# A change to a kernel

A Trainium2 kernel in Tile. Each change is traced through the code before it is run; then its result is given, and at the end why.

## The inputs

From the reference program:

~~~python
D_MODEL = 1024
BATCH = 1
SEQ = 256
DEPTH = 1
N_HEADS_ATTN = 8
HEAD_DIM = 64
ATTN_WIDTH = N_HEADS_ATTN * HEAD_DIM
MOBA_BLOCK = 256
MOBA_TOPK = 3
Q_CHUNK = 32
ROPE_THETA = 500000.0
ROT_DIM = HEAD_DIM // 4
CONV_WIDTH = 512
CONV_K = 3
N_BRANCH = 2
IN_COLS = 3 * ATTN_WIDTH + 3 * CONV_WIDTH + N_BRANCH * D_MODEL
N_GROUPS = 4
EXPERTS_PER_GROUP = 8
N_EXPERTS = N_GROUPS * EXPERTS_PER_GROUP
TOPK_IN_GROUP = 2
D_EXPERT = 512
MOE_BLOCK = 128
N_MOD = 6
EPS = 1e-6
PLE_DIM = 256
HG_HEADS = 4
HG_DK = 128
HG_DV = 128
HG_KW = HG_HEADS * HG_DK
HG_VW = HG_HEADS * HG_DV
HG_CHUNK = 64
FOX_HEADS = 8
FOX_DH = 64
FOX_W = FOX_HEADS * FOX_DH
FOX_BLOCK = 128
D_FF = ((-(-8 * D_MODEL // 3) + 255) // 256) * 256
OFF_HG_Q = 0
OFF_HG_F = OFF_HG_Q + HG_KW
OFF_HG_I = OFF_HG_F + HG_KW
OFF_HG_G = OFF_HG_I + HG_VW
OFF_FOX_Q = OFF_HG_G + HG_VW
OFF_FOX_K = OFF_FOX_Q + FOX_W
OFF_FOX_V = OFF_FOX_K + FOX_W
OFF_FOX_F = OFF_FOX_V + FOX_W
OFF_GATE = OFF_FOX_F + FOX_HEADS
def setup_inputs(seed=0):
    out = dict(first_inputs(seed))
    for name, value in second_inputs(seed + 1).items():
        if name != "x":
            out[name + "_2"] = value
    return out
def setup_inputs(seed=0):
    import zlib
    import numpy as np
    out = dict(_drawn_inputs(seed))
    spreads = {}
    factors = {'g_norm1': 4.88,
     'g_norm2': 12.185,
     'g_q': 38.724,
     'g_k': 33.949,
     'conv_b': 37.905,
     'b_rg': 200.0,
     'b_re': 64.0,
     'norm_mix_g_2': 5.412,
     'hg_lb_logits_2': 8.0,
     'hg_onorm_g_2': 31.927,
     'fox_q_norm_g_2': 168.137,
     'fox_k_norm_g_2': 184.277,
     'norm_ffn_g_2': 23.02,
     'norm_ple_g_2': 200.0,
     'p_2': 10.075,
     'w_ple_gate_2': 21.269,
     'w_ple_proj_2': 10.056,
     'fox_f_bias_2': 7.11}
    for name, (base, spread) in spreads.items():
        noise = np.random.default_rng([zlib.crc32(name.encode()), seed]).standard_normal(out[name].shape)
        drawn = base * np.exp(spread * noise) if base else spread * noise
        out[name] = __import__('jax').numpy.asarray(drawn.astype(out[name].dtype))
    for name, factor in factors.items():
        out[name] = (out[name] * factor).astype(out[name].dtype)
    return out
~~~

## The kernel

This version passes the check below. Parts that the changes do not touch are left out, as marked.

~~~python
from contextlib import ExitStack
import numpy as np
import concourse.bass as bass
import concourse.tile as tile
from concourse import mybir
F32 = mybir.dt.float32
F32R = mybir.dt.float32r
BF16 = mybir.dt.bfloat16
I32 = mybir.dt.int32
AF = mybir.ActivationFunctionType
OP = mybir.AluOpType
AX = mybir.AxisListType
PSUM = bass.MemoryType.PSUM
P = 128
T = 256
D = 1024
NE = 32
CAP = 64
EPS = 1e-6
NEG = -1.0e30
D_FF = 2816
RAW, SPL = 7, 4
RING_KINDS = ["w"] * 4 + ["r"] * RAW + ["s"] * SPL + ["w"] * 2
PLE_AT = 1, 1
RING = len(RING_KINDS)
LN_EXP = "natural_log_exp_and_others"
TABLES = {AF.Ln: LN_EXP, AF.Exp: LN_EXP, AF.Abs: LN_EXP, AF.Sigmoid: "sigmoid_and_others",
          AF.Silu: "silu_and_others"}
INPUTS = [
    "x", "c", "w_ada", "b_ada", "g_norm1", "g_norm2", "w_in", "g_q", "g_k", "conv_w", "conv_b",
    "w_pa", "w_pb", "w_o", "w_rg", "b_rg", "w_re", "b_re", "w1", "w3", "w2", "p_2",
    "norm_mix_g_2", "w_in_2", "hg_lb_logits_2", "hg_onorm_g_2", "fox_f_bias_2",
    "fox_q_norm_g_2", "fox_k_norm_g_2", "w_branch_a_2", "w_branch_b_2", "w_out_2",
    "norm_ffn_g_2", "w_ffn_gate_2", "w_ffn_up_2", "w_ffn_down_2", "norm_ple_g_2",
    "w_ple_gate_2", "w_ple_proj_2",
]
def shape_constants():
    parts, at = [], {}
    def put(name, a):
        a = np.asarray(a, np.float32).reshape(P, -1)
        at[name] = (sum(q.shape[1] for q in parts), a.shape[1])
        parts.append(a)
    i = np.arange(P)
    put("ident", np.eye(P))
    put("every32", (i % 32 == 0).astype(np.float32))
    put("causal", np.where(i[None, :] <= i[:, None], 0.0, NEG))
    put("before", (i[:, None] < i[None, :]).astype(np.float32))
    pos = np.arange(T, dtype=np.float32)
    inv = (np.float32(500000.0) ** (-np.arange(0, 16, 2, dtype=np.float32) / np.float32(16)))
    ang = (pos[:, None] * inv[None, :].astype(np.float32)).astype(np.float32)
    cos, sin = np.cos(ang).reshape(2, P, 8), np.sin(ang).reshape(2, P, 8)
# ... lines 52 to 62 left out
    put("levels", np.tile(lv, (4, 1, 1)))
# ... lines 64 to 68 left out
CONSTS, CONST_AT = shape_constants()
FIRST = sum(CONST_AT["every32"])
class Kernel:
    def __init__(self, ctx, tc, A, out, dbg=None, stop=None):
        self.tc, self.nc, self.A, self.out = tc, tc.nc, A, out
        self.scratch = tc.nc.dram_tensor("scratch", (NE, P, 4), F32, kind="Internal").ap()
        self.dbg = dbg or {}
        self.stop = stop
        pool = lambda name, bufs, **k: ctx.enter_context(tc.tile_pool(name=name, bufs=bufs, **k))
# ... lines 78 to 89 left out
    def raw(self):
        return self.raw_p.tile([P, 2048], F32, tag="raw", name="raw")
    def work(self, name="w", dt=F32):
        return self.wk.tile([P, 1024], dt, tag="wk", name=name)
    def spare(self, name):
        return self.wk.tile([P, 1024], F32, tag="xs", name=name, bufs=2)
    def half(self, name, dt=F32, n=512):
        return self.hf.tile([P, n], dt, tag="hf", name=name)
    def mm(self, dt=F32):
        return self.ps_mm.tile([P, 512], dt, tag="mm", name="mm")
    def pa(self):
        return self.ps_a.tile([P, 512], F32, tag="pa", name="pa")
    def at(self):
        return self.ps_b.tile([P, 512], F32, tag="pb", name="pb")
    def act(self, out, in_, func, **kw):
        nc, tc = self.nc, self.tc
        kept = mybir.DependencyInfo(mybir.DependencyClass.NoSync, mybir.DependencyReason.DATA)
        if TABLES[func] != self.tables:
            self.tables = TABLES[func]
            load = nc.scalar.preload_act_table_set(self.tables)
            if self.last_act is not None:
                tc.add_manual_dep(load.ins, self.last_act, kept, reason="order of activation tables")
            self.last_act = load.ins.name
        i = nc.scalar.activation(out=out, in_=in_, func=func, **kw)
        if self.last_act is not None:
            tc.add_manual_dep(i.ins, self.last_act, kept, reason="order of activation tables")
        self.last_act = i.ins.name
    def small(self, shape, name, bufs=None, dt=F32):
        return self.sm.tile(shape, dt, tag=name, name=name, **({"bufs": bufs} if bufs else {}))
    def c(self, name):
        o, n = CONST_AT[name]
        return self.cst[:, o:o + n]
    def dump(self, name, ap, dst=None):
        if name in self.dbg:
            self.nc.sync.dma_start(dst(self.dbg[name]) if dst else self.dbg[name], ap)
    def load_cols(self, W, c0, nk, ncol):
        return self.load_rows(W, 0, nk, c0, ncol)
    def load_rows(self, W, k0, nk, c0, ncol, ahead=False):
        key = (W.tensor.name, W.offset, k0, nk, c0, ncol)
        if key in self.loaded:
            return self.loaded.pop(key)
        r = self.raw()
        v = r[:, :nk * ncol].rearrange("p (k c) -> p k c", k=nk)
        self.nc.sync.dma_start(
            v, W[k0 * P:(k0 + nk) * P, c0:c0 + ncol].rearrange("(k p) c -> p k c", p=P))
        if ahead:
            self.loaded[key] = v
        return v
    def split_w(self, v):
        nc = self.nc
        a, b = v.shape[1], v.shape[2]
        hi = self.spl_p.tile([P, a, b], F32R, tag="hi", name="hi")
        lo = self.spl_p.tile([P, a, b], F32R, tag="lo", name="lo")
        nc.scalar.activation(out=hi, in_=v, func=AF.Copy)
        nc.vector.tensor_tensor(out=lo, in0=v, in1=hi.bitcast(F32), op=OP.subtract)
        return hi, lo
    def split_x(self, src, hi, lo):
        nc = self.nc
        nc.scalar.activation(out=hi, in_=src, func=AF.Copy)
        nc.vector.tensor_tensor(out=lo, in0=src, in1=hi.bitcast(F32), op=OP.subtract)
    def mm3(self, out, l, r, first, last, skip=False):
        nc = self.nc
        (lh, ll), (rh, rl) = l, r
        kw = {"skip_group_check": True} if skip else {}
        nc.tensor.matmul(out, lh, rh, start=first, stop=False, **kw)
        nc.tensor.matmul(out, lh, rl, start=False, stop=False, **kw)
        nc.tensor.matmul(out, ll, rh, start=False, stop=last, **kw)
    def stat(self, W, cols, xT, nk, consume):
        wide = 2048 // nk
        for c0 in range(cols[0], cols[1], wide):
            v = self.load_cols(W, c0, nk, min(wide, cols[1] - c0))
            for o in range(0, v.shape[2], 256):
                j = (c0 + o - cols[0]) // 256
                yield from self.stat_unit(v[:, :, o:o + 256], xT, nk, lambda ps: consume(j, ps))
    def stat_unit(self, v, xT, nk, consume):
        sub = 1024 // nk
        ps = self.mm()
        parts = {}
        for h in range(2):
            c = h * 128 // sub
            if c not in parts:
                parts[c] = self.split_w(v[:, :, c * sub:(c + 1) * sub])
            hi, lo = parts[c]
            o = (h * 128) % sub
            for k in range(nk):
                self.mm3(ps[:, h * 256:(h + 1) * 256], (hi[:, k, o:o + 128], lo[:, k, o:o + 128]), xT(k),
                         k == 0, k == nk - 1)
            if h == 1:
                consume(ps)
            yield
    def moving(self, W, c0, xT, nk, consume, split=()):
        split = list(split)
        ps = [self.mm(), self.mm()]
        for k0 in range(0, nk, 4):
            v = None if split else self.load_rows(W, k0, 4, c0, 512)
            last = k0 + 4 == nk
            parts = [self.split_w(v[:, s:s + 2, :]) for s in (0, 2)] if last else None
            order = [(t, s) for t in range(2) for s in (0, 2)] if last else [(t, s) for s in (0, 2) for t in range(2)]
            for i, (t, s) in enumerate(order):
                if not last and t == 0:
                    hi, lo = split.pop(0) if v is None else self.split_w(v[:, s:s + 2, :])
                elif last:
                    hi, lo = parts[s // 2]
# ... lines 193 to 199 left out
                if i % 2:
                    yield
    @staticmethod
    def weave(main, side, pace=1.0):
        due = 0.0
        for _ in main:
            due += pace
            while due >= 1.0:
                next(side, None)
                due -= 1.0
        for _ in side:
            pass
    @staticmethod
    def run_all(*gens):
        for g in gens:
            for _ in g:
                pass
# ... lines 217 to 229 left out
    def square_sum(self, ss, t, h, x=None):
        sq = self.half("sq")
        self.nc.scalar.activation(out=sq, in_=(x or self.xres)[t][:, h * 512:(h + 1) * 512], func=AF.Square,
                                  accum_out=ss[:, t, h:h + 1])
    def row_rstd(self, ss):
        s = self.small([P, 2], "rss2")
        self.nc.vector.tensor_tensor(out=s, in0=ss[:, :, 0], in1=ss[:, :, 1], op=OP.add)
        return self.rstd(s, D, [P, 2])
    def sums(self):
        return self.small([P, 2, 2], "rss")
    def operands(self, name="hT"):
        hi = [self.work(name + "h", F32R) for _ in range(2)]
        lo = [self.work(name + "l", F32R) for _ in range(2)]
        def xT(k):
            s = slice((k % 4) * 256, (k % 4) * 256 + 256)
            return hi[k // 4][:, s], lo[k // 4][:, s]
        return xT
# ... lines 247 to 262 left out
    def rstd_rows(self, r, name):
        nc = self.nc
        ps = self.at()
        for t in range(2):
            nc.tensor.matmul(ps[:, t * P:(t + 1) * P], r[:, t:t + 1].to_broadcast([P, P]), self.c("ident"),
                             start=True, stop=True)
        R = self.half(name)[:, 0:T]
        nc.scalar.activation(out=R, in_=ps[:, 0:T], func=AF.Copy)
        return R.unsqueeze(1).to_broadcast([P, 2, T])
    def first_norm(self):
# ... lines 273 to 284 left out
        for q0 in (0, 2):
            turned = []
            for q in (q0, q0 + 1):
# ... lines 288 to 293 left out
                turned.append(ps.rearrange("p (k t) -> p k t", k=2))
            yield
            for q, p3 in enumerate(turned):
                d = self.xnT[q0 // 2][:, 2 * q:2 * q + 2, :]
                if q == 0:
                    nc.vector.tensor_copy(d, p3)
                else:
                    nc.scalar.activation(out=d, in_=p3, func=AF.Copy)
            yield
    def modulate(self, ks, scale, shift, xT):
        nc = self.nc
        for k in ks:
            hi, lo = xT(k)
            x = self.xnT[k // 4][:, k % 4]
            f = self.half("hTf")[:, 0:T]
            nc.scalar.activation(out=hi, in_=x, func=AF.Identity, scale=scale[:, k:k + 1], bias=shift[:, k:k + 1])
            nc.vector.tensor_scalar(out=f, in0=x, scalar1=scale[:, k:k + 1], scalar2=shift[:, k:k + 1],
                                    op0=OP.mult, op1=OP.add)
            nc.vector.tensor_tensor(out=lo, in0=f, in1=hi.bitcast(F32), op=OP.subtract)
    def rows_of(self, name, groups, queue):
        n = sum(g[2] for g in groups)
        vec = self.const.tile([n, P], F32, name=name)
        o = 0
        for label, a, m in groups:
            a = a[0] if len(a.shape) == 3 else a
            queue.dma_start(vec[o:o + m], a.rearrange("a (k p) -> (a k) p", p=P))
            self.vat[label] = name, o, m
            o += m
        return vec
    def to_cols(self, name, vec):
        n = vec.shape[0]
        ps = self.at()
        self.nc.tensor.transpose(ps[:, :n], vec, self.c("ident")[:n, :n])
        self.cols[name] = self.const.tile([P, n], F32, name=name + "c")
        self.nc.vector.tensor_copy(self.cols[name], ps[:, :n])
    def consts(self):
        nc, A = self.nc, self.A
        self.vat, self.cols = {}, {}
        self.cin = self.const.tile([P, 8], F32, name="cin")
        nc.scalar.dma_start(self.cin, A["c"].rearrange("a (p k) -> (a p) k", k=8))
        self.cst = self.const.tile([P, CONSTS.shape[1]], F32, name="cst")
        nc.scalar.dma_start(self.cst[:, 0:FIRST], A["consts"][:, 0:FIRST])
        self.vec1 = self.rows_of("vec1", [("b1", A["b_ada"][:, 0:2048], 16), ("g_norm1", A["g_norm1"], 8)], nc.scalar)
        self.xres = [self.const.tile([P, D], F32, name=f"xres{t}") for t in range(2)]
# ... lines 338 to 340 left out
        sc = self.const.tile([P, 8], F32, name="silu_c")
        self.act(out=sc, in_=self.cin, func=AF.Silu)
        self.cb = self.const.tile([P, 8, 32], F32, name="cb")
        nc.vector.tensor_copy(self.cb, sc.unsqueeze(2).to_broadcast([P, 8, 32]))
    def consts_next(self):
        nc, A = self.nc, self.A
        self.wrt = self.const.tile([P, 8, 64], F32, name="wrt")
        nc.vector.memset(self.wrt, 0.0)
        nc.sync.dma_start(self.cst[:, FIRST:], A["consts"][:, FIRST:])
        self.gqk = self.const.tile([P, 2, 64], F32, name="gqk")
        self.gfx = self.const.tile([P, 2, 64], F32, name="gfx")
        self.gon = self.const.tile([P, 128], F32, name="gon")
        self.brt = self.const.tile([P, 36], F32, name="brt")
        self.fbias = self.const.tile([8, 1], F32, name="fbias")
        def spread(dst, name, n):
            nc.sync.dma_start(dst, A[name].to_broadcast([P, n]))
# ... lines 357 to 370 left out
    def consts_late(self):
        nc = self.nc
        tile_ = lambda name: self.const.tile([P, P], BF16, name=name)
        self.mask, self.identb, self.bef, self.one = (tile_(n) for n in ("maskb", "identb", "bef", "oneb"))
        self.to_cols("vec2", self.vec2)
        self.gn2c = self.col("g_norm2")
        self.lbs = self.lower_bound()
        nc.vector.tensor_scalar(out=self.gfx[:, 0], in0=self.gfx[:, 0], scalar1=0.125, scalar2=None, op0=OP.mult)
        nc.vector.tensor_copy(self.mask, self.c("causal"))
        nc.vector.tensor_copy(self.identb, self.c("ident"))
        nc.vector.tensor_copy(self.bef, self.c("before"))
        nc.vector.memset(self.one, 1.0)
    def col(self, name):
        tile_, o, n = self.vat[name]
        return self.cols[tile_][:, o:o + n]
    def ada_load(self, j):
        w = self.A["w_ada"][0].rearrange("(p k) c -> p k c", k=8)
        out = []
        for half in range(2):
            v = self.raw().rearrange("p (k c) -> p k c", k=4)
            self.nc.sync.dma_start(v, w[:, 4 * half:4 * half + 4, 512 * j:512 * j + 512])
            out.append(v)
        return out
    def ada_product(self, v):
        nc = self.nc
        ps = self.pa()
        for half in range(2):
            for g in range(4):
                nc.tensor.matmul(ps[32 * g:32 * g + 32], self.cb[:, 4 * half + g, :], v[half][:, g, :],
                                 start=half == 0, stop=half == 1, tile_position=(0, 32 * g))
            yield
        row = self.half("adarow")
        nc.vector.tensor_copy(row, ps)
        self.ada_row = row
    def ada_cols(self, j, row, cols):
        nc = self.nc
        ps = self.at()
        for m in range(4):
            nc.tensor.matmul(ps[:, m:m + 1], row[:, m * P:(m + 1) * P], self.c("every32"), start=True, stop=True)
        o = 4 * (j % 6)
        nc.vector.tensor_tensor(out=cols[:, 4 * (j % 2):4 * (j % 2) + 4], in0=ps[:, 0:4],
                                in1=self.col("b1" if j < 4 else "b2")[:, o:o + 4], op=OP.add)
    def ada(self, j, cols=None, rows=None):
        nc = self.nc
        if rows is not None:
            b = self.half("brow")
            nc.gpsimd.dma_start(b, self.A["b_ada"][:, 512 * j:512 * j + 512].to_broadcast([P, 512]))
        self.run_all(self.ada_product(self.ada_load(j)))
        if cols is not None:
            self.ada_cols(j, self.ada_row, cols)
        else:
            ps = self.at()
            nc.tensor.matmul(ps, self.c("every32").to_broadcast([P, P]), self.ada_row, start=True, stop=True)
            nc.vector.tensor_tensor(out=rows[:, 512 * (j % 2):512 * (j % 2) + 512], in0=ps, in1=b, op=OP.add)
    def head_norm(self, ps, gain, dst, rms=None):
        nc = self.nc
        sq = self.half("hsq")
        nc.scalar.activation(out=sq, in_=ps, func=AF.Square, **({} if rms is None else {"scale": rms}))
        ss = self.small([P, 8], "hss")
        nc.vector.tensor_reduce(out=ss, in_=sq.rearrange("p (h d) -> p h d", h=8), axis=AX.X, op=OP.add)
# ... lines 431 to 450 left out
    def att_prep(self, qk, crow=None):
# ... lines 452 to 457 left out
        if crow is None:
            kT = self.work("kT").rearrange("p (h t) -> p h t", h=4)
            key = lambda h: kT[:, h // 2, :]
        else:
            kz = [self.work("kz").rearrange("p (h t) -> p h t", h=4) for _ in range(2)]
            for i, z in enumerate(kz):
# ... lines 464 to 471 left out
        def put(dst, p4, s, z):
            nc.vector.tensor_copy(dst[0:64, 0:4:2, s], p4[0:64, 2 * z:2 * z + 2])
            nc.scalar.activation(out=dst[64:128, 1:4:2, s], in_=p4[64:128, 2 * z:2 * z + 2], func=AF.Copy)
        for t in range(2):
            s = slice(t * P, (t + 1) * P)
            for half in range(2):
# ... lines 478 to 485 left out
                elif crow is None:
                    nc.vector.tensor_copy(kT[:, :, s], p4)
                else:
                    for z in range(2):
                        put(kz[z], p4, s, z)
                yield
    def attention(self, qk, vt, crow=None, ccol=None):
        nc = self.nc
        ident = self.c("ident")
        yield from self.att_prep(qk, crow)
        qz, key = self.att_q, self.att_key
        mx, nb, sm, rs = (self.small([P, 2, 8], n, 2) for n in ("a_mx", "a_nb", "a_sm", "a_rs"))
        units = [(0, range(0, 4)), (0, range(4, 8))] + [(1, range(2 * i, 2 * i + 2)) for i in range(4)]
        def scores(i):
            t, hs = units[i]
            L = P * (t + 1)
            ps = self.pa()
            pv = ps.rearrange("p (h s) -> p h s", h=len(hs))
            for i, h in enumerate(hs):
                o = pv[:, i, :]
                nc.tensor.matmul(o, qz[h // 4][:, h % 4, t * P:(t + 1) * P], key(h)[:, 0:L], start=True, stop=True)
                nc.tensor.matmul(o[:, L - P:L], self.identb, self.mask, start=False, stop=True,
                                 skip_group_check=True)
            return pv
        def softmax(i, pv):
            t, hs = units[i]
            n = len(hs)
            L = P * (t + 1)
            hsl = slice(hs[0], hs[0] + n)
            nc.vector.tensor_reduce(out=mx[:, t, hsl], in_=pv, axis=AX.X, op=OP.max)
            if ccol is None:
                nc.vector.tensor_scalar(out=nb[:, t, hsl], in0=mx[:, t, hsl], scalar1=-0.125, scalar2=None,
                                        op0=OP.mult)
                scale = 0.125
            else:
                cc = ccol[:, t, hsl]
                nc.vector.tensor_tensor(out=mx[:, t, hsl], in0=mx[:, t, hsl], in1=cc, op=OP.add)
# ... lines 523 to 533 left out
        def turn(pr):
            ps = self.at()
            pt = self.half("a_pt")
            for b in range(4):
                nc.tensor.transpose(ps[:, b * P:(b + 1) * P], pr[:, b * P:(b + 1) * P], ident)
            nc.scalar.activation(out=pt, in_=ps, func=AF.Copy)
            return pt
# ... lines 541 to 543 left out
            ps = self.at()
            o = ps[:, 0:n * 64].rearrange("p (j t) -> p j t", j=n // 2)
            for i, h in enumerate(hs):
                e = 64 * (h % 2)
                for k in range(t + 1):
                    c = i * P * (t + 1) + k * P
                    nc.tensor.matmul(o[e:e + 64, i // 2, :], vt[:, k, 64 * h:64 * h + 64], pt[:, c:c + P],
                                     start=k == 0, stop=k == t)
            s = slice(t * P, (t + 1) * P)
            j = hs[0] // 2
            self.split_x(o, self.att_hi[:, j:j + n // 2, s], self.att_lo[:, j:j + n // 2, s])
        sc = scores(0)
        yield
        for i in range(6):
            nx = scores(i + 1) if i < 5 else None
            pr = softmax(i, sc)
            yield
            pt = turn(pr)
            yield
            values(i, pt)
            yield
            sc = nx
    def att_new(self):
        hi = self.work("ath", F32R).rearrange("p (k t) -> p k t", k=4)
        lo = self.work("atl", F32R).rearrange("p (k t) -> p k t", k=4)
        self.att_hi, self.att_lo = hi, lo
        return lambda k: (hi[:, k, :], lo[:, k, :])
    def merge(self, gate, Wa, ya, Wb, yb):
        nc = self.nc
        mh = [self.work("mh", F32R) for _ in range(2)]
        ml = [self.work("ml", F32R) for _ in range(2)]
        wa = wb = None
        for j in range(4):
            sig = [gate(br, j) for br in range(2)]
            if j % 2 == 0:
                wa = self.load_cols(Wa, j * 256, 4, 512)
                wb = self.load_cols(Wb, j * 256, 4, 512)
            o = (j % 2) * 256
            for w, y, s in ((wb, yb, sig[1]), (wa, ya, sig[0])):
                def cons(ps):
                    nc.vector.tensor_tensor(out=s, in0=ps, in1=s, op=OP.mult)
                self.run_all(self.stat_unit(w[:, :, o:o + 256], y, 4, cons))
            nc.vector.tensor_tensor(out=sig[0], in0=sig[0], in1=sig[1], op=OP.add)
            d = slice((j % 2) * 512, (j % 2) * 512 + 512)
            self.split_x(sig[0], mh[j // 2][:, d], ml[j // 2][:, d])
        def xT(k):
            s = slice((k % 4) * 256, (k % 4) * 256 + 256)
            return mh[k // 4][:, s], ml[k // 4][:, s]
        return xT
    def start(self, w_in, sc1, sh1, hT, proj):
        nc = self.nc
        w = {2: self.ada_load(2), 0: self.ada_load(0)}
        v = [self.load_rows(w_in, 0, 4, 512 * i, 512) for i in range(2)]
        for j in (3, 1):
            w[j] = self.ada_load(j)
        for i in range(2):
            self.load_rows(w_in, 4, 4, 512 * i, 512, ahead=True)
        def scale(h, row):
            k = slice(4 * h, 4 * h + 4)
            self.ada_cols(2 + h, row, sc1)
            nc.vector.scalar_tensor_tensor(out=sc1[:, k], in0=sc1[:, k], scalar=1.0, in1=self.col("g_norm1")[:, k],
                                           op0=OP.add, op1=OP.mult)
        self.to_cols("vec1", self.vec1)
        norm = self.first_norm()
        self.run_all(self.ada_product(w[2]))
        scale(0, self.ada_row)
        a = self.ada_product(w[0])
        next(a)
        next(norm)
        next(norm)
        self.run_all(a)
        q = proj(0, [self.split_w(v[0][:, s:s + 2]) for s in (0, 2)])
        self.ada_cols(0, self.ada_row, sh1)
        next(norm)
        self.modulate((0, 1), sc1, sh1, hT)
        next(q)
        self.modulate((2, 3), sc1, sh1, hT)
        next(q)
        next(norm)
        k = proj(1, [self.split_w(v[1][:, s:s + 2]) for s in (0, 2)])
        a, b = self.ada_product(w[3]), self.ada_product(w[1])
        self.run_all(a)
        row = self.ada_row
        self.run_all(b)
        scale(1, row)
        self.ada_cols(1, self.ada_row, sh1)
        self.modulate((4, 5, 6, 7), sc1, sh1, hT)
        for _ in range(2):
            next(k)
        return q, k
    def block1(self):
        nc, A = self.nc, self.A
        w_in = A["w_in"][0]
        col = lambda n: self.const.tile([P, 8], F32, name=n)
# ... lines 638 to 647 left out
        self.consts_late()
        self.run_all(*proj)
        self.run_all(self.moving(w_in, 1024, hT, 8,
                                 lambda t, ps: nc.scalar.activation(out=vt[:, t], in_=ps, func=AF.Copy)))
        for t in range(2):
            self.rope(t, qk[t])
            self.dump("qk1", qk[t], lambda d: d[t])
        ya = self.att_new()
        ybh = self.work("ybh", F32R)
        ybl = self.work("ybl", F32R)
        cv = {}
        def conv(j, ps):
            i, m = divmod(j, 2)
            if i == 0:
                cv["x", m] = self.half("cx")
                nc.scalar.activation(out=cv["x", m], in_=ps, func=AF.Copy)
            elif i == 1:
                u = self.half("cu", n=516).rearrange("p (j t) -> p j t", j=2)
                nc.vector.memset(u[:, :, 0:2], 0.0)
                nc.vector.tensor_tensor(out=u[:, :, 2:258], in0=ps.rearrange("p (j t) -> p j t", j=2),
                                        in1=cv["x", m].rearrange("p (j t) -> p j t", j=2), op=OP.mult)
                y = self.half("cy")
                for jj in range(2):
                    k = 2 * m + jj
                    s = slice(jj * 256, jj * 256 + 256)
                    w = [self.col("conv_w")[:, 4 * q + k:4 * q + k + 1] for q in range(3)]
                    nc.vector.tensor_scalar(out=y[:, s], in0=u[:, jj, 0:256], scalar1=w[0], scalar2=None, op0=OP.mult)
                    for q in (1, 2):
                        nc.vector.scalar_tensor_tensor(out=y[:, s], in0=u[:, jj, q:q + 256], scalar=w[q],
                                                       in1=y[:, s], op0=OP.mult, op1=OP.add)
                cv["y", m] = y
            else:
                y = cv["y", m]
                for jj in range(2):
                    k = 2 * m + jj
                    s = slice(jj * 256, jj * 256 + 256)
                    nc.vector.scalar_tensor_tensor(out=y[:, s], in0=y[:, s],
                                                   scalar=self.col("conv_b")[:, k:k + 1], in1=ps[:, s],
                                                   op0=OP.add, op1=OP.mult)
                d = slice(m * 512, m * 512 + 512)
                self.split_x(y, ybh[:, d], ybl[:, d])
        yb = lambda k: (ybh[:, k * 256:(k + 1) * 256], ybl[:, k * 256:(k + 1) * 256])
        row = {n: self.work(n) for n in ("ga1", "ga2")}
        self.ga2 = row["ga2"]
        conv_at = [(0, 0), (1, 2), (2, 1)]
        ada = [(4, dict(rows=row["ga1"])), (5, dict(rows=row["ga1"])), (6, dict(cols=self.sh2c)),
               (7, dict(cols=self.sh2c)), (8, dict(cols=self.sc2c)), (9, dict(cols=self.sc2c)),
               (10, dict(rows=row["ga2"])), (11, dict(rows=row["ga2"]))]
        def main():
            n = 0
            for i, b in conv_at:
                for j in range(2):
                    c0 = 1536 + 512 * b + 256 * j
                    yield from self.stat(w_in, (c0, c0 + 256), hT, 8, lambda _, ps: conv(2 * i + j, ps))
                    if (i, j) == PLE_AT:
                        yield from self.ple_proj()
                    for jj, kw in ada[n:n + (2 if n >= 4 else 1)]:
                        self.ada(jj, **kw)
                        n += 1
                        yield
        self.weave(main(), self.attention(qk, vt), 1.2)
        self.router_weights()
        def gate(br, j):
            v = self.load_cols(w_in, 3072 + br * D + j * 256, 8, 256)
            s = self.half("sig")
            self.run_all(self.stat_unit(v, hT, 8, lambda ps: self.act(out=s, in_=ps, func=AF.Sigmoid)))
            return s
        mT = self.merge(gate, A["w_pa"][0], ya, A["w_pb"][0], yb)
        ga1 = row["ga1"]
        ss = self.sums()
        self.x1 = [self.work("x1") for _ in range(2)]
        x1T = [self.spare("x1T") for _ in range(2)]
        for h in range(2):
            for k0 in (0, 4):
                self.load_rows(A["w_o"][0], k0, 4, 512 * h, 512, ahead=True)
        self.fetch_experts(4)
        for h in range(2):
            s = slice(h * 512, h * 512 + 512)
            def fin(t, ps):
                tmp = self.half("res")
                nc.vector.tensor_tensor(out=tmp, in0=ps, in1=ga1[:, s], op=OP.mult)
                x1 = self.x1[t]
                nc.vector.tensor_tensor(out=x1[:, s], in0=self.xres[t][:, s], in1=tmp, op=OP.add)
                ps = self.at()
                for j in range(4):
                    nc.tensor.transpose(ps[:, j * P:(j + 1) * P], x1[:, h * 512 + j * P:h * 512 + (j + 1) * P],
                                        self.c("ident"))
                self.square_sum(ss, t, h, self.x1)
                d = x1T[h].rearrange("p (j t) -> p j t", j=4)[:, :, t * P:(t + 1) * P]
                nc.vector.tensor_copy(d, ps.rearrange("p (j t) -> p j t", j=4))
                nc.gpsimd.tensor_copy(self.xres[t][:, s], x1[:, s])
            self.run_all(self.moving(A["w_o"][0], 512 * h, mT, 8, fin))
        for t in range(2):
            self.dump("x1", self.x1[t], lambda d: d[t])
        self.rstd2 = self.const.tile([P, 2], F32, name="rstd2")
        nc.vector.tensor_copy(self.rstd2, self.row_rstd(ss))
        self.router(x1T, self.rstd2)
    def router_weights(self):
        nc = self.nc
        self.g2c = g = self.const.tile([P, 8], F32, name="g2c")
        nc.vector.scalar_tensor_tensor(out=g, in0=self.sc2c, scalar=1.0, in1=self.gn2c, op0=OP.add,
                                       op1=OP.mult)
        ps = self.at()
        for k in range(8):
            nc.tensor.matmul(ps[:, 0:36], self.sh2c[:, k:k + 1].to_broadcast([P, P]), self.wrt[:, k, 0:36], start=k == 0,
                             stop=k == 7)
        nc.vector.tensor_tensor(out=self.brt, in0=ps[:, 0:36], in1=self.brt, op=OP.add)
        nc.vector.tensor_tensor(out=self.wrt, in0=self.wrt, in1=g.unsqueeze(2).to_broadcast([P, 8, 64]), op=OP.mult)
    def router(self, x1T, r):
# ... lines 757 to 765 left out
        self.lg = self.const.tile([P, 2, 36], F32, name="lg")
# ... lines 767 to 771 left out
    def routing(self):
# ... lines 773 to 775 left out
        t_ = lambda name, shape, dt=F32: self.const.tile(shape, dt, name=name)
        B = lambda a, n: a.unsqueeze(2).to_broadcast([P, 2, n])
        gl = lg[:, :, 0:4]
        def first_max(val, n, tag):
            m = t_("m" + tag, [P, 2])
            v.tensor_reduce(out=m, in_=val, axis=AX.X, op=OP.max)
            oh = t_("oh" + tag, [P, 2, n])
            v.tensor_tensor(out=oh, in0=val, in1=B(m, n), op=OP.is_equal)
            v.tensor_tensor(out=oh, in0=oh, in1=self.c(f"down{n}").unsqueeze(1).to_broadcast([P, 2, n]), op=OP.mult)
            f = t_("f" + tag, [P, 2])
            v.tensor_reduce(out=f, in_=oh, axis=AX.X, op=OP.max)
            v.tensor_tensor(out=oh, in0=oh, in1=B(f, n), op=OP.is_equal)
            return m, oh
# ... lines 789 to 845 left out
    def fetch_experts(self, n):
        while len(self.expert_q) < n and self.expert_next < len(self.expert_order):
# ... lines 848 to 857 left out
            for j, tag in enumerate(("hi", "lo")):
                if kind == "w":
                    v = self.work("ew").rearrange("p (k c) -> p k c", k=2)
                else:
                    v = self.spl_p.tile([P, 2, 512], F32, tag=tag, name=tag)
# ... lines 863 to 865 left out
    def expert_tile(self):
        v = self.expert_q.pop(0)
        self.fetch_experts(RING)
        return v
    def plan_experts(self):
        A = self.A
        self.expert_q, self.expert_order, self.expert_next = [], [], 0
        for e in range(0, NE, 2):
            for W, k0, c0 in ((A["w1"], 0, 0), (A["w1"], 4, 0), (A["w3"], 0, 0), (A["w3"], 4, 0), (A["w2"], 0, 0),
                              (A["w2"], 0, 512)):
                for i in range(2):
                    self.expert_order.append((W[0][e + i, k0 * P:(k0 + 4) * P], c0))
    def gather(self, E, X):
        nc = self.nc
        for k0 in (0, 4):
            ps = self.pa() if k0 else self.at()
            for k in range(k0, k0 + 4):
                o = ps[:, (k - k0) * P:(k - k0 + 1) * P]
                for t in range(2):
                    nc.tensor.matmul(o, self.x1[t][:, k * P:(k + 1) * P], E[:, t], start=t == 0, stop=t == 1)
                if k % 2:
                    nc.scalar.activation(out=X(k), in_=o, func=AF.Identity, scale=self.g2c[:, k:k + 1],
                                         bias=self.sh2c[:, k:k + 1])
                else:
                    nc.vector.tensor_scalar(out=X(k), in0=o, scalar1=self.g2c[:, k:k + 1],
                                            scalar2=self.sh2c[:, k:k + 1], op0=OP.mult, op1=OP.add)
    def moe(self):
# ... lines 893 to 895 left out
        X = self.moe_in(0)
        for e in range(0, NE, 2):
# ... lines 898 to 900 left out
            E = self.half("moeE")[:, 0:T].rearrange("p (t c) -> p t c", t=2)
# ... lines 902 to 907 left out
            if e + 2 < NE:
                X = self.moe_in(e + 2)
            self.moe_down(hid, ET, ws)
    def moe_in(self, e):
        Er = self.half("moeEr")[:, 0:T].rearrange("p (t c) -> p t c", t=2)
        for t in range(2):
            for i in range(2):
                self.nc.vector.tensor_scalar(out=Er[:, t, i * CAP:(i + 1) * CAP], in0=self.c("iota")[:, 0:CAP],
                                             scalar1=self.slot[:, t, e + i:e + i + 1], scalar2=self.rstd2[:, t:t + 1],
                                             op0=OP.is_equal, op1=OP.mult)
        X = self.spare("moeX").rearrange("p (k c) -> p k c", k=8)
        self.gather(Er, lambda k: X[:, k])
        return X
    def moe_back(self, e, E):
# ... lines 922 to 927 left out
        ET = self.half("moeET", F32R)[:, 0:T]
# ... lines 929 to 970 left out
    def scatter(self, ET, yh, yl, sl):
        nc = self.nc
        for t in range(2):
            ps = self.pa()
            nc.tensor.matmul(ps, ET[:, t * P:(t + 1) * P], yh, start=True, stop=False)
            nc.tensor.matmul(ps, ET[:, t * P:(t + 1) * P], yl, start=False, stop=True)
            nc.vector.tensor_tensor(out=self.xres[t][:, sl], in0=self.xres[t][:, sl], in1=ps, op=OP.add)
    def moe_overflow(self):
        nc, tc = self.nc, self.tc
        cnt = nc.values_load(self.maxcnt[0:1, 0:1], min_val=0, max_val=T)
        with tc.If(cnt > CAP):
            sw = self.half("ov_sw")[:, 0:4 * NE].rearrange("p (e j) -> p e j", j=4)
            for t in range(2):
                nc.vector.tensor_copy(sw[:, :, t], self.slot[:, t])
                nc.vector.tensor_copy(sw[:, :, 2 + t], self.We[:, t])
            nc.sync.dma_start(self.scratch.rearrange("e p j -> p e j"), sw)
            with tc.For_i(0, NE, 1) as e:
                self.overflow_expert(e)
    def overflow_expert(self, e):
        nc, A = self.nc, self.A
        col = self.small([P, 4], "ov_col")
        nc.sync.dma_start(col, self.scratch[bass.ds(e, 1)].rearrange("a p j -> p (a j)"))
        def piece(W, k, c0):
            v = self.half("ov_w")
            nc.sync.dma_start(v, W[bass.ds(e, 1), k * P:(k + 1) * P, c0:c0 + 512].rearrange("a p c -> p (a c)"))
            return v
        for off in (CAP, CAP + P):
# ... lines 998 to 1005 left out
            X = [self.half("ov_X").rearrange("p (k j) -> p k j", k=4) for _ in range(2)]
# ... lines 1007 to 1010 left out
            ET = self.half("ov_ET", F32R)
# ... lines 1012 to 1044 left out
    def block2(self):
        nc, A = self.nc, self.A
# ... lines 1047 to 1053 left out
        r = self.const.tile([P, 2], F32, name="rstd3")
        nc.vector.tensor_copy(r, self.row_rstd(ss))
        R = self.rstd_rows(r, "rrow")
# ... lines 1057 to 1059 left out
        def eat_q(j, ps):
            s = slice(j * 512, j * 512 + 512)
            a = self.half("hgq_")
            nc.vector.tensor_tensor(out=three(a), in0=three(ps), in1=R, op=OP.mult)
            self.act(out=qs[:, s], in_=a, func=AF.Sigmoid)
            nc.vector.tensor_tensor(out=qs[:, s], in0=a, in1=qs[:, s], op=OP.mult)
        def eat_f(j, ps):
            s = slice(j * 512, j * 512 + 512)
            nc.vector.tensor_tensor(out=three(fs[:, s]), in0=three(ps), in1=R, op=OP.mult)
            self.act(out=fs[:, s], in_=fs[:, s], func=AF.Sigmoid)
        self.run_all(self.stat(w, (512, 1024), hT, 8, eat_f), self.stat(w, (0, 512), hT, 8, eat_q))
        qk = [self.work("fqk") for _ in range(2)]
        vt = self.work("fvt").rearrange("p (t c) -> p t c", t=2)
        hg = {}
        def fox_in():
            for i in range(2):
                yield from self.moving(w, 2048 + 512 * i, hT, 8, lambda t, ps: self.head_norm(
                    ps, self.gfx[:, i], qk[t][:, 512 * i:512 * i + 512], r[:, t:t + 1]))
            hg["c"] = self.fox_decay(w, hT, R)
            yield from self.moving(w, 3072, hT, 8, lambda t, ps: nc.scalar.activation(
                out=vt[:, t], in_=ps, func=AF.Copy, scale=r[:, t:t + 1]))
        self.weave(fox_in(), self.hgrn_scores(qs, fs, self.lbs, hg), 1.0)
# ... lines 1082 to 1084 left out
        crow, ccol = hg["c"]
        yb = self.att_new()
        ya = {}
        def rest_in():
            for c0, d in ((1024, vi), (1536, sg)):
                yield from self.moving(w, c0, hT, 8, lambda t, ps: nc.scalar.activation(
                    out=d[:, t], in_=ps, func=AF.Copy, scale=r[:, t:t + 1]))
            for br in range(2):
                for j in range(4):
                    g = gates[2 * br + j // 2][:, (j % 2) * 512:(j % 2) * 512 + 512]
                    c0 = 3592 + br * D + j * 256
                    yield from self.stat(w, (c0, c0 + 256), hT, 8,
                                         lambda _, ps: nc.vector.tensor_tensor(out=three(g), in0=three(ps), in1=R,
                                                                               op=OP.mult))
        def chains():
            att = self.attention(qk, vt, crow, ccol)
            for _ in range(12):
                next(att)
                yield
            o = yield from self.hgrn_out(hg, vi, sg)
            yield from att
            yield from self.hgrn_gate(o, sg, ya)
        self.weave(rest_in(), chains(), 1.25)
        for g in gates:
            self.act(out=g, in_=g, func=AF.Sigmoid)
        mT = self.merge(lambda br, j: gates[2 * br + j // 2][:, (j % 2) * 512:(j % 2) * 512 + 512],
                        A["w_branch_a_2"][0], ya["x"], A["w_branch_b_2"][0], yb)
        hT = self.operands("fT")
        ss = self.sums()
        self.residual(A["w_out_2"][0], mT, hT, ss)
        for t in range(2):
            self.dump("x3", self.xres[t], lambda d: d[t])
        hT, r = self.ffn(hT, self.row_rstd(ss))
        for h in range(2):
            s = slice(h * 512, h * 512 + 512)
            def fin(t, ps):
                g = self.half("res")
                self.act(out=g, in_=ps, func=AF.Sigmoid, scale=r[:, t:t + 1])
                nc.vector.tensor_tensor(out=g, in0=g, in1=self.proj[t][:, s], op=OP.mult)
                nc.vector.tensor_tensor(out=g, in0=g, in1=self.xres[t][:, s], op=OP.add)
                nc.sync.dma_start(self.out[0, t * P:(t + 1) * P, s], g)
            self.run_all(self.moving(A["w_ple_gate_2"][0], 512 * h, hT, 8, fin))
    def residual(self, W, xT, hT, ss):
        nc = self.nc
        for h in range(2):
            s = slice(h * 512, h * 512 + 512)
            def fin(t, ps):
                nc.vector.tensor_tensor(out=self.xres[t][:, s], in0=self.xres[t][:, s], in1=ps, op=OP.add)
                if t == 1:
                    self.turned(hT, h, self.col("norm_ffn_g_2"))
                self.square_sum(ss, t, h)
            self.run_all(self.moving(W, 512 * h, xT, 8, fin))
    def lower_bound(self):
        nc = self.nc
        l = self.col("hg_lb_logits_2").rearrange("p (a h) -> p a h", a=2)
        m = self.const.tile([P, 4], F32, name="lbm")
        nc.vector.tensor_tensor(out=m, in0=l[:, 0], in1=l[:, 1], op=OP.max)
        e = self.const.tile([P, 2, 4], F32, name="lbe")
# ... lines 1143 to 1147 left out
        lb = self.const.tile([P, 2, 4], F32, name="lb")
# ... lines 1149 to 1151 left out
    def hgrn_scores(self, qs, fs, lb, out):
# ... lines 1153 to 1167 left out
        self.dump("b", b)
        yield
        qp = [self.work("qp") for i in range(2)]
        kp = [self.work("kp") for i in range(2)]
# ... lines 1172 to 1174 left out
        S = [self.pa() for _ in range(2)]
# ... lines 1176 to 1180 left out
        ST = [self.work("ST") for _ in range(2)]
        acc = self.half("hgacc")[:, 0:256].rearrange("p (g t) -> p g t", g=8)
        def diag(l, kk, qq):
            d = self.at()
            for h in range(4):
                self.hg_diag(d, h, kk, qq)
            d = d[:, 0:256].rearrange("p (g t) -> p g t", t=32)
            mask = lv[:, l].unsqueeze(1).to_broadcast([P, 8, 32])
            if l == 0:
                v.tensor_tensor(out=acc, in0=d, in1=mask, op=OP.mult)
            else:
                tmp = self.half("hgtmp")[:, 0:256].rearrange("p (g t) -> p g t", g=8)
                v.tensor_tensor(out=tmp, in0=d, in1=mask, op=OP.mult)
                nc.gpsimd.tensor_tensor(out=acc, in0=acc, in1=tmp, op=OP.add)
        sd = [ST[0][:, 0:512], ST[0][:, 512:1024]]
        s01 = ST[1][:, 0:512]
        for li, m in enumerate((128, 64, 32, 16, 8, 4, 2, 1)):
# ... lines 1198 to 1207 left out
            nc.gpsimd.tensor_tensor(out=kv[:, :, 0, :], in0=kv[:, :, 0, :], in1=view(kf)[:, :, 0, :], op=OP.mult)
            yield
            if m == 128:
                S01 = self.at()
# ... lines 1212 to 1229 left out
        diag(5, kf, qs)
        yield
        for i in range(2):
            for r in range(4):
# ... lines 1234 to 1236 left out
    def hgrn_out(self, hg, vi, sg):
# ... lines 1238 to 1241 left out
        for t in range(2):
# ... lines 1243 to 1259 left out
            o_.append(o)
            yield
        return o_
    def hgrn_gate(self, o_, sg, out):
# ... lines 1264 to 1267 left out
        for t in range(2):
# ... lines 1269 to 1276 left out
            self.split_x(ps.rearrange("p (h t) -> p h t", h=4), hh[:, :, t * P:(t + 1) * P], hl[:, :, t * P:(t + 1) * P])
            yield
        out["x"] = lambda k: (hh[:, k, :], hl[:, k, :])
    def hg_diag(self, d, h, kk, qq):
        for i in range(2):
            for r in range(4):
                c = h * 256 + i * P + r * 32
                self.nc.tensor.matmul(d[32 * r:32 * r + 32, (i * 4 + h) * 32:(i * 4 + h) * 32 + 32], kk[:, c:c + 32],
                                      qq[:, c:c + 32], start=True, stop=True, skip_group_check=True,
                                      tile_position=(0, 32 * r))
    def fox_decay(self, w, hT, R):
# ... lines 1288 to 1312 left out
        ccol = self.const.tile([P, 2, 8], F32, name="fox_cc")
# ... lines 1314 to 1319 left out
    def ple_proj(self):
        nc, A = self.nc, self.A
        p = self.half("p_in").rearrange("p (t d) -> p t d", t=2)
        nc.gpsimd.dma_start(p, A["p_2"][0, 0].rearrange("(t p) d -> p t d", p=P))
        ps = self.at()
        for k in range(2):
            for t in range(2):
                nc.tensor.transpose(ps[:, k * 256 + t * P:k * 256 + (t + 1) * P], p[:, t, k * P:(k + 1) * P],
                                    self.c("ident"))
        ph, pl = self.half("p_h", F32R), self.half("p_l", F32R)
        self.split_x(ps, ph, pl)
        self.proj = [self.const.tile([P, D], F32, name=f"proj{t}") for t in range(2)]
        v = self.load_rows(A["w_ple_proj_2"][0], 0, 2, 0, D)
        w = [self.split_w(v[:, k:k + 1]) for k in range(2)]
        for t in range(2):
            for h in range(2):
                hs = slice(h * 512, h * 512 + 512)
                ps = self.mm()
                for k in range(2):
                    s = slice(k * 256 + t * P, k * 256 + (t + 1) * P)
                    self.mm3(ps, (ph[:, s], pl[:, s]), (w[k][0][:, 0, hs], w[k][1][:, 0, hs]), k == 0, k == 1)
                nc.scalar.activation(out=self.proj[t][:, hs], in_=ps, func=AF.Copy)
            yield
    def ffn(self, hT, r):
        nc, A = self.nc, self.A
        R = self.rstd_rows(r, "rrow")
# ... lines 1346 to 1349 left out
        for j in range(nj + 1):
            if j < nj:
                ps = []
                for w in (wg, wu):
                    v = self.load_cols(w, j * 256, 8, 256)
                    self.run_all(self.stat_unit(v, hT, 8, ps.append))
                g = self.half("ffg")
                nc.vector.tensor_tensor(out=g.rearrange("p (j t) -> p j t", j=2),
# ... lines 1358 to 1405 left out
def build(tc, A, out, dbg=None, stop=None):
    with ExitStack() as ctx:
        Kernel(ctx, tc, A, out, dbg, stop).run()
def kernel(**inputs):
# ... lines 1410 to 1414 left out
    A = {n: nc.dram_tensor(n, a.shape, mybir.dt.from_np(a.dtype), kind="ExternalInput").ap()
         for n, a in arrays.items()}
    out = nc.dram_tensor("out", (1, T, D), F32, kind="ExternalOutput").ap()
# ... lines 1418 to 1422 left out
~~~

## The check

Each version is built for the chip and then run in the instruction-level simulator with its race detector on. The run must end, and the outputs must be finite and agree with the reference within bounds. A version can fail by a data race, a semaphore race, a deadlock, NaN or inf, wrong values, a read of memory that it has not written, or a refusal by the build. The simulator fills memory that was never written with NaN and refuses most reads of bytes that still belong to an earlier tile. Tile gives a tile its slot at its first write; tiles of one tag take their slots in the order in which the code first writes them, while other ready work may be reordered; a deadlock over slots is found when the kernel is built. The race detector takes semaphore waits and drains, with what follows from them, as order. Queue order serves between TensorE's matmuls and transposes, except in the row-tile case below; on another engine it does not order a compute instruction's write after an earlier compute instruction's read, whatever the distance. It also counts as data races, when nothing orders them, two engines on one PSUM bank and 32-partition quadrant, reads included; two matmuls from different row tiles of one tiling mode into one bank and quadrant; and two Pool instructions in which different Q7 cores both read or both write the same 16 partitions, the cores being counted from each operand's start partition. A wait on an engine's compute instruction covers its earlier compute instructions. Most reads of SBUF or PSUM bytes last written under another tensor's name are refused, padding included.

## Change 1, to the kernel above

~~~diff
--- before.py
+++ after.py
@@ -21,7 +21,8 @@
 D_FF = 2816
 RAW, SPL = 7, 4
 RING_KINDS = ["w"] * 4 + ["r"] * RAW + ["s"] * SPL + ["w"] * 2
-PLE_AT = 1, 1
+PLE_AT = 0, 1
+ADA_AT = (1, 0), (2, 0)
 RING = len(RING_KINDS)
 LN_EXP = "natural_log_exp_and_others"
 TABLES = {AF.Ln: LN_EXP, AF.Exp: LN_EXP, AF.Abs: LN_EXP, AF.Sigmoid: "sigmoid_and_others",
@@ -568,7 +569,7 @@
         lo = self.work("atl", F32R).rearrange("p (k t) -> p k t", k=4)
         self.att_hi, self.att_lo = hi, lo
         return lambda k: (hi[:, k, :], lo[:, k, :])
-    def merge(self, gate, Wa, ya, Wb, yb):
+    def merge(self, gate, Wa, ya, Wb, yb, side=iter(())):
         nc = self.nc
         mh = [self.work("mh", F32R) for _ in range(2)]
         ml = [self.work("ml", F32R) for _ in range(2)]
@@ -583,6 +584,7 @@
                 def cons(ps):
                     nc.vector.tensor_tensor(out=s, in0=ps, in1=s, op=OP.mult)
                 self.run_all(self.stat_unit(w[:, :, o:o + 256], y, 4, cons))
+                next(side, None)
             nc.vector.tensor_tensor(out=sig[0], in0=sig[0], in1=sig[1], op=OP.add)
             d = slice((j % 2) * 512, (j % 2) * 512 + 512)
             self.split_x(sig[0], mh[j // 2][:, d], ml[j // 2][:, d])
@@ -693,17 +695,20 @@
         ada = [(4, dict(rows=row["ga1"])), (5, dict(rows=row["ga1"])), (6, dict(cols=self.sh2c)),
                (7, dict(cols=self.sh2c)), (8, dict(cols=self.sc2c)), (9, dict(cols=self.sc2c)),
                (10, dict(rows=row["ga2"])), (11, dict(rows=row["ga2"]))]
+        def more():
+            for jj, kw in ada:
+                self.ada(jj, **kw)
+                yield
+        more = more()
         def main():
-            n = 0
             for i, b in conv_at:
                 for j in range(2):
                     c0 = 1536 + 512 * b + 256 * j
                     yield from self.stat(w_in, (c0, c0 + 256), hT, 8, lambda _, ps: conv(2 * i + j, ps))
                     if (i, j) == PLE_AT:
                         yield from self.ple_proj()
-                    for jj, kw in ada[n:n + (2 if n >= 4 else 1)]:
-                        self.ada(jj, **kw)
-                        n += 1
+                    if (i, j) in ADA_AT:
+                        next(more)
                         yield
         self.weave(main(), self.attention(qk, vt), 1.2)
         self.router_weights()
@@ -712,7 +717,9 @@
             s = self.half("sig")
             self.run_all(self.stat_unit(v, hT, 8, lambda ps: self.act(out=s, in_=ps, func=AF.Sigmoid)))
             return s
-        mT = self.merge(gate, A["w_pa"][0], ya, A["w_pb"][0], yb)
+        mT = self.merge(gate, A["w_pa"][0], ya, A["w_pb"][0], yb, more)
+        self.run_all(more)
+        self.router_weights()
         ga1 = row["ga1"]
         ss = self.sums()
         self.x1 = [self.work("x1") for _ in range(2)]
~~~

### Trace

1. The diff, hunk by hunk.
   - Constants: `PLE_AT` moves from (1, 1) to (0, 1). New `ADA_AT = (1, 0), (2, 0)`.
   - `merge` gains a parameter `side=iter(())`.
   - `merge` calls `next(side, None)` after each of its two `stat_unit` runs per `j`, so 8 calls in all.
   - `block1`: the list `ada` is now consumed by a generator `more`. `main` advances it only at `ADA_AT`. This touches `ga1`, `ga2`, `sh2c`, `sc2c`, tags `raw`, `hf`, and PSUM tags `pa`, `pb`.
   - `block1` after the gate: `merge(..., more)`, then `self.run_all(more)`, then `self.router_weights()`. No hunk removes a line `self.router_weights()`.

2. Does `PLE_AT` at (0, 1) read something not yet written? `ple_proj` reads `p_2` by its own DMA, `self.c("ident")`, and `w_ple_proj_2`, and it creates `self.proj` itself. None of these comes from the convolution or from `ada`. In `half` tiles, `cv["x", 0]` and `cv["x", 1]` are held across it now, where `cv["y", 0]` and `cv["y", 1]` were held before: two either way, plus `p_in`, `p_h`, `p_l`. This place closes on equal holding. `self.proj` lives in `const` and is read only in the last stage.

3. Trips of `main`. `conv_at` gives i = 0, 1, 2, each with j = 0, 1.
   - (0, 0): stat, no `ada`.
   - (0, 1): stat, then `ple_proj`.
   - (1, 0): stat, `next(more)` runs `self.ada(4, rows=ga1)`.
   - (1, 1): stat only.
   - (2, 0): `next(more)` runs `self.ada(5, rows=ga1)`.
   - (2, 1): stat only.
   When `main` ends, two entries have run, 4 and 5. Before the change the slice took one entry at n = 0, 1, 2, 3 and two entries at n = 4 and at n = 6, which makes all eight entries. `next(more)` without a default cannot raise here, since the generator has eight yields.

4. Does the closure named `more` clash? `def more()` is called once, and then the name is bound to the generator. The body does not refer to its own name, and `main` reads the rebound name, so the binding holds.

5. Trips of `side` in `merge`. For j = 0 the first inner trip (`wb`) advances to `ada(6, cols=sh2c)` and the second to `ada(7, cols=sh2c)`. For j = 1: 8 and 9, both into `sc2c`. For j = 2: 10 and 11, into `ga2`. For j = 3, `next(side, None)` gives None twice. So `run_all(more)` afterwards is empty. `ga1` is complete before `fin` reads it. The call in `block2` uses the default empty iterator, and every `next` on it returns None.

6. Does the interleaving hold slots in a cycle? While `wa`, `wb` are held over two values of `j`, each `ada` takes two `raw` tiles, which its eight matmuls finish reading before `adarow` is copied. With `RAW` = 7, two are held and five circulate, and no matmul of `ada` needs a later raw tile. `sig` holds two `half` tiles, and `ada` adds `adarow` and, with rows, `brow`. The depth of `hf` is among the left-out lines of `__init__`, so its sum cannot be formed. The old weave held more `half` tiles than these four at once, `cx` or `cy` beside `hsq`-like attention tiles. No cycle shows in the printed code. The new matmuls of `ada` use `pa` and `pb` tiles, distinct from the `mm` tile being accumulated, so no accumulation group is interrupted in its bank.

7. Which `router_weights` calls remain? The third `block1` hunk ends with the unmarked lines `self.weave(main(), self.attention(qk, vt), 1.2)` and `self.router_weights()`. The next hunk adds another `self.router_weights()` after `merge`. Both stand in the new text, so the method is traced twice: once right after the weave, once after `run_all(more)`.

8. What does the first call read? `nc.vector.scalar_tensor_tensor(out=g, in0=self.sc2c, scalar=1.0, in1=self.gn2c, ...)` reads all 8 columns of `sc2c`. Then the matmuls take `self.sh2c[:, k:k + 1].to_broadcast([P, P])` for k = 0 to 7. Who writes them? The printed writers are `ada_cols(j, row, cols)` for j = 6, 7 (`cols[:, 0:4]`, `cols[:, 4:8]` of `sh2c`) and j = 8, 9 (the same halves of `sc2c`). By step 5 all four are traced inside `merge`, after this first call. Tile derives dependencies from the accesses in the order in which they are traced, so a later write cannot serve as the producer of an earlier read; at most it is ordered after it. The first call reads `[P, 8]` F32 tiles with no earlier write.

9. Could a left-out line fill these tiles? `col = lambda n: self.const.tile([P, 8], F32, name=n)` is printed, and the lines after it, where the columns are made, are left out. Before the change four `ada_cols` calls covered every column, so the passing code had no need of a fill. A fill is not seen and is not assumed. If one existed, step 10 would still apply.

10. What does the second call do, apart from the unwritten read? It repeats `self.brt = ps + self.brt` and `self.wrt = self.wrt * g` in place. After two calls `wrt` carries two factors of `g`, and `brt` carries two bias products, the second formed with already scaled weights. The router would pick from wrong logits, with `b_re` and `b_rg` scaled large but the weights wrong as well. That would be a wrong-value fault, met later than step 8. `g2c` is allocated twice under one `const` name; the first tile's readers all lie in the first call, so the second can follow them.

11. Ranking. The read of `sc2c` and `sh2c` ahead of any write is certain on every schedule and comes before the merge. A never-written SBUF read is refused, or gives NaN through `g2c`, `brt` and `wrt`. The refusal of the read itself comes first. The double scaling of `wrt` and `brt` stands behind it. A builder that refuses a tile with no write before its read would be the nearest other ending, and the printed lines do not settle that. The forecast is a failure by a read of memory that was never written.

Verdict before the run: it reads memory that it has not written, or goes out of bounds (chance of passing: 3 in 100).

### Result

The version read memory that it had not written, or went out of bounds.

~~~text
RuntimeError: Attempt to read data for sbuf tensor sc2c_101 (id: 16) accessed memory that's uninitialized
~~~

## Trying a fix

Steps 7 and 8 found it: the message's sc2c_101 is the tile `self.sc2c`, read in `router_weights` by the call left after the weave, before entries 8 and 9 write it inside `merge`. The repair must leave only the call after `self.run_all(more)`, which also removes step 10's double scaling.

~~~diff
--- before.py
+++ after.py
@@ -712,5 +712,4 @@
                         yield
         self.weave(main(), self.attention(qk, vt), 1.2)
-        self.router_weights()
         def gate(br, j):
             v = self.load_cols(w_in, 3072 + br * D + j * 256, 8, 256)
~~~

The remaining call follows all eight `ada` entries, so `sc2c` and `sh2c` have all 8 columns written, and `wrt` and `brt` are updated once, before `router`. The new risk is slots: `merge` holds two `sig` tiles in tag `hf` while `ada` adds `adarow` and `brow`, and two `raw` tiles beside the 7. The `hf` depth is not printed, but each added tile is released within its entry, so a pass is likely. Chance of passing: 85 in 100.

The patched version passed the check.

The pass confirms that the unpatched early call was the fault and that slots suffice in this order; it was not run on a chip. The patch cures the fault, adds no order and gives up nothing of the change, whose `PLE_AT`, `ADA_AT` and `side` lines stay. The forecast's "two `raw` tiles beside the 7" is false: `ada_load` takes its two from the 7 of `RAW`. No other place needs mending.

## Why change 1 failed

Dependencies follow traced order, so a writer traced later cannot feed an earlier read. In the kernel before the change, `main` ran all eight `ada` entries before `self.router_weights()`, and that protected the call.

A chip would be harmed too (not run). By the code, leftover SBUF bytes would go through `g2c` into `wrt`, and leftover `sh2c` into `brt`, both updated in place, so the second call would not undo them.

The trace in hindsight. The forecast was right. Steps 5, 7 and 8 decided it, and they hold but for a label in step 7: the hunk that ends with the old call is the first of the two in `block1`, the fourth of the diff, not "the third `block1` hunk". Recounted: two entries in `main`, six in the first six of eight `side` calls, two calls that give None; before the change 1+1+1+1+2+2 = 8. Step 6 leaned on the depth of `hf`, which is left out, and its claim that the old weave held more `half` tiles was not counted; the patched version's pass shows that the slots suffice. The failing run settles step 9, since no left-out line fills `sc2c` before the read, and step 11, since the build let the read through. The double scaling of step 10 is absent from the patched version, which calls `router_weights` once.

To carry over. When work that fills a tile is deferred into a later generator and its consumer is moved after it, check that the old consumer call was really removed, and count which entries have been traced when each remaining call runs.
